# A change to a kernel

A Trainium2 kernel in raw Bass. Each change is traced through the code before it is run; then its result is given, and at the end why.

## The inputs

From the reference program:

~~~python
D_MODEL = 1024
BATCH = 1
SEQ = 256
DEPTH = 1
CHUNK = 64
D_CONV = D_MODEL
CONV_WIDTH = 31
D_SGU = D_MODEL
SGU_BLOCK = 128
SGU_GROUPS = 8
SGU_GROUP_DIM = D_SGU // SGU_GROUPS
D_IN = 2 * D_CONV + 2 * D_SGU + 2 * D_MODEL
SPLITS = (D_CONV, 2 * D_CONV, 2 * D_CONV + 2 * D_SGU, 2 * D_CONV + 2 * D_SGU + D_MODEL)
N_EXPERTS = 32
TOP_K = 4
D_EXPERT = D_MODEL
SWIGLU_LIMIT = 7.0
SWIGLU_ALPHA = 1.702
MOE_BLOCK = 128
LN_EPS = 1e-5
DEEPNORM_ALPHA = float((2 * DEPTH) ** 0.25)
DEEPNORM_BETA = float((8 * DEPTH) ** -0.25)
DEPTH_2 = 2
N_MIXERS = 2
N_POOL_LAYERS = (DEPTH_2 + 1) // 2
N_GDN_LAYERS = DEPTH_2 // 2
PLE_DIM = 256
D_FF = 4 * D_MODEL
POOL_WINDOWS = (2, 4, 8, 16)
N_POOL_GROUPS = len(POOL_WINDOWS)
POOL_GROUP = D_MODEL // N_POOL_GROUPS
GDN_HEADS = 8
GDN_HEAD_DIM = 128
GDN_KEY_DIM = GDN_HEADS * GDN_HEAD_DIM
GDN_VAL_DIM = GDN_HEADS * GDN_HEAD_DIM
GDN_CONV_DIM = 2 * GDN_KEY_DIM + GDN_VAL_DIM
CONV_WIDTH_2 = 4
RMS_EPS = 1e-6
L2_EPS = 1e-6
def setup_inputs(seed=0):
    out = dict(first_inputs(seed))
    for name, value in second_inputs(seed + 1).items():
        if name != "x":
            out[name + "_2"] = value
    return out
def setup_inputs(seed=0):
    import zlib
    import numpy as np
    out = dict(_drawn_inputs(seed))
    spreads = {}
    factors = {'b_mod': 4.473,
     'b_in': 8.0,
     'conv_b': 8.0,
     'ln_a_g': 8.0,
     'ln_a_b': 33.121,
     'b_a': 23.851,
     'ln_v_g': 8.0,
     'ln_v_b': 38.342,
     'b_s': 7.676,
     'b_b': 25.721,
     'b_out': 8.0,
     'b_router': 22.125,
     'b_gu': 8.0,
     'b_dn': 8.0,
     'post2_b': 3.048,
     'pool_b_2': 4.198,
     'gdn_norm_w_2': 25.824,
     'ple_gate_b_2': 8.0}
    for name, (base, spread) in spreads.items():
        noise = np.random.default_rng([zlib.crc32(name.encode()), seed]).standard_normal(out[name].shape)
        drawn = base * np.exp(spread * noise) if base else spread * noise
        out[name] = __import__('jax').numpy.asarray(drawn.astype(out[name].dtype))
    for name, factor in factors.items():
        out[name] = (out[name] * factor).astype(out[name].dtype)
    return out
~~~

## The kernel

This version passes the check below. Parts that the changes do not touch are left out, as marked.

~~~python
from contextlib import ExitStack
import concourse.bass as bass
from concourse import mybir
F32 = mybir.dt.float32
F32R = mybir.dt.float32r
BF16 = mybir.dt.bfloat16
I32 = mybir.dt.int32
ALU = mybir.AluOpType
ACT = mybir.ActivationFunctionType
AX = mybir.AxisListType
P = 128
BANKS = 8
BANK = 512
# ... lines 14 to 18 left out
BLK = 64
# ... lines 20 to 26 left out
def build(nc, A, out):
    S, D = A["x"].shape[1], A["x"].shape[2]
    NT = S // P
    ND = D // P
    NH = D // BANK
    TAPS = A["conv_w"].shape[1]
    PADC = TAPS - 1
    NE = A["w_router"].shape[2]
# ... lines 35 to 37 left out
    ALPHA1 = 2.0 ** 0.25
# ... lines 39 to 47 left out
    with ctx:
        def sb(name, shape, dt=F32):
            return ctx.enter_context(nc.sbuf_tensor(name, shape, dt))
        def sem(name):
            return ctx.enter_context(nc.semaphore(name))
# ... lines 53 to 58 left out
        apad = sb("apad", [P, ND, PADC + S])
        gain_bc = sb("gain_bc", [P, D])
        bias_bc = sb("bias_bc", [P, D])
        g2_bc = sb("g2_bc", [P, D])
        cols = sb("cols", [P, BANK])
        ident = sb("ident", [P, P])
        ones = sb("ones", [P, P])
        minus_half = sb("minus_half", [P, 8])
        before = sb("before", [P, P])
# ... lines 68 to 76 left out
        cond = sb("cond", [P, ND, 32])
        modc = sb("modc", [P, 48])
        sc1p = sb("sc1p", [P, ND])
        sc2p = sb("sc2p", [P, ND])
# ... lines 81 to 86 left out
        top8 = sb("top8", [P, NT, 8])
        rsum = sb("rsum", [P, NT])
        counts = sb("counts", [1, NE], I32)
        gateT = sb("gateT", [NE, S])
# ... lines 91 to 97 left out
        banks = [ctx.enter_context(nc.psum_tensor(f"bank{i}", [P, BANK], F32)) for i in range(BANKS)]
        def a(i, w=1):
            return area[:, i * 2048:(i + w) * 2048]
        def feat(i):
            return a(i).rearrange("p (m t) -> p m t", t=S)
        def tok(i):
            return a(i).rearrange("p (t d) -> p t d", d=D)
        def half(i, j):
            return area[:, i * 2048 + j * 1024:i * 2048 + (j + 1) * 1024].rearrange("p (h d) -> p h d", d=P)
# ... lines 107 to 110 left out
        x_tok = tok(0)
# ... lines 112 to 122 left out
        C = D // BANK
# ... lines 124 to 173 left out
        def split_unit(eng, i, part):
            raw = ring[:, i % RING2, :, :]
            if part == "high":
                eng.wait_ge(w_full[i % RING2], landed_count(PRE + i))
                eng.wait_ge(w_used, PRE + NU * NE + max(i - SPLITS + 1, 0))
                nc.scalar.activation(unit_high(i), raw, ACT.Copy).then_inc(w_high, 1)
            else:
                eng.wait_ge(w_high, i + 1)
                nc.vector.tensor_tensor(unit_low(i), raw, unit_high(i), ALU.subtract).then_inc(w_split, 1)
        class Splitter:
            def __init__(self, eng, part):
                self.eng, self.part, self.next = eng, part, 0
            def below(self, end):
                for i in range(self.next, min(end, len(stream) - PRE)):
                    split_unit(self.eng, i, self.part)
                self.next = max(self.next, end)
        first_group, total = {}, [0]
        def group(name, n, align=None):
            while align is not None and total[0] % BANKS != align:
                total[0] += 1
            first_group[name] = total[0]
# ... lines 195 to 202 stand in the diff
        group("pool_tok", 4)
        for i in range(2):
            if i == 1:
                group("x4T", 4)
# ... lines 207 to 241 left out
        def G(name, i=0):
            return first_group[name] + i
        def bank(g):
            return banks[g % BANKS]
# ... lines 246 to 259 left out
        bank_full = [sem(f"bank_full{i}") for i in range(BANKS)]
        bank_free = [sem(f"bank_free{i}") for i in range(BANKS)]
        def claim(pe, g):
            if used[g] > 1:
                pe.wait_ge(bank_free[g % BANKS], used[g] - 1)
        def full(eng, g):
            eng.wait_ge(bank_full[g % BANKS], used[g])
        def emptied(eng, g):
            eng.wait_ge(bank_free[g % BANKS], used[g])
        def fills(ins, g):
            ins.then_inc(bank_full[g % BANKS], 1)
        def empties(ins, g):
            ins.then_inc(bank_free[g % BANKS], 1)
# ... lines 273 to 278 left out
        root_asked, root_given = sem("root_asked"), sem("root_given")
        x_in = sem("x_in")
        packs_in = sem("packs_in")
        ws_in = sem("ws_in")
# ... lines 283 to 288 stand in the diff
        dve_step = sem("dve_step")
        act_step = sem("act_step")
        conv_step = sem("conv_step")
        cond_ready = sem("cond_ready")
# ... lines 293 to 299 left out
        m_ready = sem("m_ready")
        route_ready = sem("route_ready")
        bgu_ready = sem("bgu_ready")
        areas_free = sem("areas_free")
        moe_pe, moe_dve, moe_act = sem("moe_pe"), sem("moe_dve"), sem("moe_act")
        diag_ready = sem("diag_ready")
# ... lines 306 to 321 left out
        assert c0 <= BANK
# ... lines 323 to 325 left out
        ws_raw, wsT = half(9, 0), half(9, 1)
        mod_row = area[:, 8 * 2048 + 1024:9 * 2048].rearrange("p (r n) -> p r n", n=BANK)
        row8 = area[0:1, 8 * 2048:8 * 2048 + D]
        def col(name, i):
            return cols[:, COL[name] + i:COL[name] + i + 1]
        def rows(v):
            return v.rearrange("(r n) -> r n", n=P)
        window = apad[:, :, :].rearrange("p m t -> p (m t)")[:, 0:len(WINDOWS) * 3 * P]\
            .rearrange("p (g b t) -> p g b t", g=len(WINDOWS), b=3)
        pool_scale_bc, pool_b_row = a(7)[:, 0:D], a(7)[0:1, D:2 * D]
        H = {}
        for name, (i, j) in dict(qkT=(1, 0), kbg=(1, 1), kT=(6, 0), kbT=(6, 1), qT=(7, 0), DT=(7, 1), AT=(8, 0),
                                 X=(8, 1), XT=(9, 0), T=(9, 1), state=(10, 0), g_row=(10, 1)).items():
            H[name] = half(i, j)
        per_head = g2_bc[:, :].rearrange("p (h d) -> p h d", d=P)
# ... lines 341 to 347 stand in the diff
        actT = w6[:, 1024:1536].rearrange("p (j s) -> p j s", s=P)
        y_blk = w6[:, 1536:2048]
        spread = w7[:, 0:256].rearrange("p (t s) -> p t s", s=P)
        spread_T = w7[:, 256:512]
        slots = w3[:, 0:512].rearrange("p (b t s) -> p b t s", b=2, s=2 * BLK)
        xg_o = w7[:, 640:1152].rearrange("p (d s) -> p d s", s=BLK)
        slots_o = w7[:, 1920:2048].rearrange("p (t s) -> p t s", s=BLK)
# ... lines 355 to 358 left out
        b_dn_sb = area[0:NE, 4 * 2048:4 * 2048 + D]
        R = {n: rt[:, i, :, :] for i, n in enumerate(
            ("logits", "above", "equal", "prefix", "tmp", "sel", "ex", "gates", "pos", "tmp2"))}
        s_ = {n: sm[:, i, :, :] for i, n in enumerate(
            ("b", "al", "abs", "sp", "gl", "beta", "g", "last", "eg", "kd", "ssq", "ssk", "sso", "ea", "t0"))}
        class Steps:
# ... lines 365 to 369 left out
            def did(self, eng, where, step):
                e, b = where
                base = self.base + e * self.per
                if isinstance(b, int):
                    eng.wait_ge(self.sem, base + self.main[step])
                else:
                    eng.wait_ge(self.sem, b * self.over_len + (base - self.over_len + self.over[step]))
            def started(self, eng, where, less=0):
                e, b = where
                base = self.base + e * self.per - less
                if isinstance(b, int):
                    eng.wait_ge(self.sem, base + (NBLK - 1) * self.over_len)
                else:
                    eng.wait_ge(self.sem, b * self.over_len + (base - self.over_len))
# ... lines 384 to 392 stand in the diff
                    with eng.Else():
# ... lines 394 to 399 stand in the diff
            def load(n):
                s = slot_of(n)
                if n >= PRE + RING2:
                    sp.wait_ge(w_split, n - PRE - RING2 + 1)
                elif n >= PRE:
                    sp.wait_ge(w_used, PRE + ER * (expert_uses(s) - 1) + s + 1)
                elif n >= RING:
                    sp.wait_ge(w_used, n - RING + 1)
                sp.dma_start(ring[:, s, :, :], stream[n][1]).then_inc(w_full[s], 16)
# ... lines 409 to 417 left out
            for e in range(NE):
                for u in range(NU):
                    n, s = NU * e + u, expert_slot(e, u)
                    if n >= ER:
                        sp.wait_ge(w_used, PRE + n - ER + 1)
                    elif n < RING:
                        sp.wait_ge(w_used, PRE - RING + n + 1)
                    elif n == RING:
                        sp.wait_ge(areas_free, 1)
# ... lines 427 to 433 stand in the diff
            sp.wait_ge(x_ready, 5 * NT)
            sp.dma_start(out[0].rearrange("(t p) d -> p t d", p=P), x_tok).then_inc(out_done, 16)
            sp.wait_ge(out_done, 16)
        @block.gpsimd
        def _(pool):
            n = [0]
            def link(ins):
                n[0] += 1
                ins.then_inc(pool_step, 1)
                pool.wait_ge(pool_step, n[0])
# ... lines 444 to 446 left out
            link(nc.gpsimd.memset(ident[:, :], 0.0))
            masked(ident[:, :], [[-1, P]], 0, 1, ALU.not_equal, 1.0)
            link(nc.gpsimd.memset(ones[:, :], 1.0))
            link(nc.gpsimd.memset(minus_half[:, :], -0.5))
            nc.gpsimd.memset(apad[:, :, 0:PADC], 0.0).then_inc(consts, 1)
            roots = [0]
            def inverse_root(t):
                roots[0] += 1
                pool.wait_ge(root_asked, roots[0])
                nc.gpsimd.tensor_tensor(t, t, minus_half[:, 0:t.shape[1]], ALU.pow).then_inc(root_given, 1)
# ... lines 457 to 484 left out
            nc.gpsimd.memset(top8[:, :, :], 0.0).then_inc(consts, 1)
# ... lines 486 to 504 left out
            load_norm(1)
            norm_root()
            for e in range(4):
                emptied(pool, G("convT", e))
# ... lines 509 to 519 stand in the diff
                masked(near, [[0, 2], [1, P]], 0, -1, ALU.is_ge, 0.0)
                masked(near, [[0, 2], [-1, P]], w - 1, 1, ALU.is_ge, 0.0)
                masked(far, [[-1, P]], w - 1 - P, 1, ALU.is_ge, 0.0)
                link(nc.gpsimd.tensor_scalar(window[:, gi, 0, 0:w], window[:, gi, 0, 0:w], float(w), None, ALU.mult))
                link(nc.gpsimd.tensor_tensor(window[:, gi, 0, 0:w], window[:, gi, 0, 0:w], inv_pos[:, 0:w], ALU.mult))
                for b in range(2):
                    link(nc.gpsimd.tensor_tensor(window[:, gi, b, :], window[:, gi, b, :], ident[:, :],
# ... lines 527 to 531 left out
            load((a(6).rearrange("p (g k d) -> p g k d", g=4, k=2),
                  A["pool_w_2"][0].rearrange("g (k p) d -> p g k d", p=P)),
                 (pool_scale_bc, A["pool_scale_2"][0:1, :].to_broadcast([P, D])),
                 (pool_b_row, A["pool_b_2"][0].rearrange("(o g) d -> o (g d)", o=1)),
                 (alog_bc[:, :], A["gdn_a_log_2"][0:1, :].to_broadcast([P, HEADS])),
                 (dt_bc[:, :], A["gdn_dt_bias_2"][0:1, :].to_broadcast([P, HEADS])),
                 (normw_bc[:, :], A["gdn_norm_w_2"][0:1, :].to_broadcast([P, P])),
# ... lines 539 to 564 left out
        def _(pe):
            mm = nc.tensor.matmul
            owed = [False]
            def settle(ins):
                if owed[0]:
                    ins.then_inc(w_used, 1)
                    owed[0] = False
# ... lines 572 to 583 left out
            def feature_major(name, gname, xT, n_slab, first=0):
                n0 = first_unit[name]
                for s in range(n_slab):
                    u = [unit_ready(n0 + 2 * s), unit_ready(n0 + 2 * s + 1)]
                    for q in range(2):
                        g = G(gname, 2 * (first + s) + q)
                        claim(pe, g)
                        for m in range(2):
                            for k in range(ND):
                                c = (2 * q + m) * P
                                ins = mm(bank(g)[:, m * S:(m + 1) * S], u[k // UK][:, k % UK, c:c + P],
                                         xT[:, k, :], start=k == 0, stop=k == ND - 1)
                                settle(ins)
                                if q == 1 and m == 1 and k == UK - 1:
                                    ins.then_inc(w_used, 1)
                        fills(ins, g)
                    owed[0] = True
            def token_major(name, gname, lhs, n_slab, bias=None):
                n0 = first_unit[name]
                for s in range(n_slab):
                    u = [unit_ready(n0 + 2 * s), unit_ready(n0 + 2 * s + 1)]
                    for t in range(NT):
                        g = G(gname, NT * s + t)
                        claim(pe, g)
                        if bias is not None:
                            mm(bank(g)[:, :], ones[0:1, :], bias[0:1, BANK * s:BANK * (s + 1)],
                               start=True, stop=False)
                        for k in range(ND):
                            ins = mm(bank(g)[:, :], lhs(k, t), u[k // UK][:, k % UK, :],
                                     start=k == 0 and bias is None, stop=k == ND - 1)
                            settle(ins)
                            if t == NT - 1 and k == UK - 1:
                                ins.then_inc(w_used, 1)
                        fills(ins, g)
                    owed[0] = True
# ... lines 619 to 672 left out
            def tokens_of(xT):
                return lambda k, t: xT[:, k, t * P:(t + 1) * P]
# ... lines 675 to 688 left out
            def to_tokens(gname, src, wait=None):
                for hf in range(NH):
                    for t in range(NT):
                        if wait:
                            wait(hf)
                        transposed(G(gname, NT * hf + t),
                                   [(src[:, 4 * hf + m, t * P:(t + 1) * P], m * P) for m in range(4)])
# ... lines 696 to 745 left out
            to_tokens("convT", feat(3))
# ... lines 747 to 749 left out
            for q in range(4):
                g = G("mix", q)
                claim(pe, g)
                for m in range(2):
                    gr = 2 * q + m
                    for t in range(NT):
                        o = bank(g)[:, m * S + t * P:m * S + (t + 1) * P]
                        mm(o, ones[0:1, :], b_s_row[0:1, gr * P:(gr + 1) * P], start=True, stop=False)
                        ins = mm(o, vt[:, t, gr * P:(gr + 1) * P], wsT[:, gr, :], start=False, stop=True)
                fills(ins, g)
            for q in range(4):
                emptied(pe, G("mix", q))
            feature_major("w_b", "w_b", feat(5), C)
            to_features("yaT", tok(8), xn_ready, NT)
# ... lines 764 to 794 stand in the diff
            sel = R["sel"]
            mm(bank(g)[:, 0:NE], before[:, :], sel[:, 0, :], start=True, stop=True)
            mm(bank(g)[:, NE:2 * NE], before[:, :], sel[:, 1, :], start=True, stop=False)
            mm(bank(g)[:, NE:2 * NE], ones[:, :], sel[:, 0, :], start=False, stop=True)
            mm(bank(g)[0:1, 2 * NE:3 * NE], ones[:, 0:1], sel[:, 0, :], start=True, stop=False)
            ins = mm(bank(g)[0:1, 2 * NE:3 * NE], ones[:, 0:1], sel[:, 1, :], start=False, stop=True)
            fills(ins, g)
            pe.wait_ge(route_ready, 3)
            transposed(G("gateT"), [(gate_of[:, t, 0:NE], t * P) for t in range(NT)])
            for q in range(4):
                emptied(pe, G("h2_tok", q))
            emptied(pe, G("pos"))
            bX, bG, bU, bT = banks[4], banks[5], banks[6], banks[7]
            def step(ins):
                ins.then_inc(moe_pe, 1)
            def gather_pair(bk, p, dh):
                for d in range(UK):
                    for t in range(NT):
                        ins = mm(bk[:, d * P:(d + 1) * P], h2_tok[:, t, (UK * dh + d) * P:(UK * dh + d + 1) * P],
                                 slots[:, p, t, :], start=t == 0, stop=t == NT - 1)
                step(ins)
# ... lines 816 to 856 left out
            def down(w, last):
                for n, v in enumerate(DN_ORDER):
# ... lines 859 to 862 left out
                    for k in range(2):
                        for hf in range(2):
                            c = k * D + hf * BANK
                            ins = mm(bT[hf * BLK:(hf + 1) * BLK, :], actT[:, 2 * i + k, fh * BLK:(fh + 1) * BLK],
# ... lines 867 to 871 left out
            def scatter(st, y, last=False):
                for t in range(NT):
                    for hf in range(2):
                        ins = mm(banks[2 * t + hf][:, :], st[hf * BLK:(hf + 1) * BLK, t * P:(t + 1) * P],
                                 y[hf * BLK:(hf + 1) * BLK, :], start=False, stop=last)
                        if last:
                            fills(ins, G("moe", 2 * t + hf))
                        if t == 0 and hf == 0:
                            first = ins
                if not last:
# ... lines 882 to 893 stand in the diff
                t, hf = i // NH, i % NH
                ins = mm(banks[i][:, :], gateT[:, t * P:(t + 1) * P], b_dn_sb[:, hf * BANK:(hf + 1) * BANK],
                         start=True, stop=False)
            step(ins)
            def overflow(w):
                DV.did(pe, w, "slots1")
                AC.started(pe, w, less=1)
                gather(slots_o)
                gate_up_bias()
                DV.did(pe, w, "tokens")
                gate_and_up(w, xg_o, False)
                AC.started(pe, w)
                scatter(spread_T, y_blk)
                spread_transposed(w, spread)
                activation_T(w, 0, bG)
                activation_T(w, 1, bU)
                down(w, False)
            def last_block(w):
                pair, j = w[0] // 2, w[0] % 2
                DV.started(pe, w)
                gate_up_bias()
                gate_and_up(w, xg[:, pair % 2, :, j * BLK:(j + 1) * BLK], True)
                AC.started(pe, w)
                scatter(spread_T, y_blk).then_inc(w_used, 1)
                DV.did(pe, w, "next_slots1")
                gather_pair(bX, (pair + 1) % 2, j)
                activation_T(w, 0, bG)
                activation_T(w, 1, bU)
# ... lines 922 to 928 stand in the diff
            for t in range(NT):
                pe.wait_ge(x_ready, t + 1)
                for gi in range(4):
                    g = G("pooled", gi)
                    if t == 0:
                        claim(pe, g)
                    for m in range(2):
                        o = bank(g)[:, m * S + t * P:m * S + (t + 1) * P]
                        fs = slice((2 * gi + m) * P, (2 * gi + m + 1) * P)
                        ins = mm(o, x_tok[:, t, fs], window[:, gi, t, :], start=True, stop=t == 0)
                        if t == 1:
                            ins = mm(o, x_tok[:, 0, fs], window[:, gi, 2, :], start=False, stop=True)
                    if t == NT - 1:
                        fills(ins, g)
            pe.wait_ge(scaled, 3)
            pw = a(6).rearrange("p (g k d) -> p g k d", g=4, k=2)
            pooled = feat(8)
            for hf in range(NH):
# ... lines 947 to 1123 left out
        def _(act):
            f = nc.scalar.activation
            n = [0]
            def link(ins):
                n[0] += 1
                ins.then_inc(act_step, 1)
                act.wait_ge(act_step, n[0])
# ... lines 1131 to 1165 left out
            pairs("hT", lambda m, ps: f(feat(1)[:, m, :], ps, ACT.Identity, bias=modc[:, m:m + 1],
                                        scale=sc1p[:, m:m + 1]))
            pairs("a_gate", lambda m, ps: f(feat(3)[:, m, :], ps, ACT.Sigmoid, bias=col("b_in", ND + m)))
            for s in range(C):
                for t in range(NT):
                    g = G("v", NT * s + t)
                    full(act, g)
                    empties(f(tok(4)[:, t, s * BANK:(s + 1) * BANK], bank(g)[:, :], ACT.Gelu), g)
            def modulation_row(r):
                g = G("mod2", r)
                full(act, g)
                empties(f(mod_row[:, r, :], bank(g)[:, :], ACT.Copy), g)
            pairs("u", lambda m, ps: f(feat(5)[:, m, :], ps, ACT.Gelu, bias=col("b_in", 2 * ND + m)), (0, 1))
            modulation_row(0)
            pairs("u", lambda m, ps: f(feat(5)[:, m, :], ps, ACT.Gelu, bias=col("b_in", 2 * ND + m)), (2, 3))
            pairs("g_a", lambda m, ps: f(feat(6)[:, m, :], ps, ACT.Sigmoid, bias=col("b_in", 4 * ND + m)), (0, 1))
            modulation_row(1)
            pairs("g_a", lambda m, ps: f(feat(6)[:, m, :], ps, ACT.Sigmoid, bias=col("b_in", 4 * ND + m)), (2, 3))
            pairs("g_b", lambda m, ps: f(feat(7)[:, m, :], ps, ACT.Sigmoid, bias=col("b_in", 5 * ND + m)))
            for hf in range(NH):
                for t in range(NT):
                    g = G("convT", NT * hf + t)
                    full(act, g)
# ... lines 1189 to 1207 stand in the diff
                PE.did(act, w, "spread_T")
                f(st, banks[4][:, 0:S], ACT.Copy).then_inc(moe_act, 1)
                if isinstance(w[1], int):
                    act.wait_ge(w_used, PRE + (w[0] + 1) * NU)
                else:
# ... lines 1213 to 1219 stand in the diff
                g = G("pooled", q)
                full(act, g)
                empties(f(feat(8)[:, 2 * q:2 * q + 2, :], bank(g)[:, :].rearrange("p (m t) -> p m t", m=2),
                          ACT.Copy), g)
            def copy_high(gname):
                for q in range(4):
                    g = G(gname, q)
                    full(act, g)
                    f(feat_r(X_HIGH)[:, 2 * q:2 * q + 2, :], bank(g)[:, :].rearrange("p (m t) -> p m t", m=2),
                      ACT.Copy).then_inc(x_high, 1)
            def ffn(i):
# ... lines 1231 to 1235 left out
                empties(f(area[:, 8 * 2048 + 512:8 * 2048 + 1024], bank(g)[:, :], ACT.Copy), g)
                for s in range(NH):
# ... lines 1238 to 1296 left out
            f(s_["sp"], s_["abs"], ACT.Ln, bias=1.0).then_inc(gdn_act, 1)
# ... lines 1298 to 1307 left out
            def decay_columns(n_):
                dve_gave()
                link(f(s_["eg"][:, n_, :], s_["g"][:, n_, :], ACT.Exp))
                f(s_["kd"][:, n_, :], s_["kd"][:, n_, :], ACT.Exp).then_inc(gdn_act, 1)
# ... lines 1312 to 1315 left out
            for n_ in range(NT):
# ... lines 1317 to 1320 left out
                f(H["g_row"], H["g_row"], ACT.Exp).then_inc(gdn_act, 1)
# ... lines 1322 to 1340 left out
                for q in range(2):
                    g = G(f"oT.{n_}", q)
                    full(act, g)
                    f(tok_r(2)[:, n_, q * BANK:(q + 1) * BANK], bank(g)[:, :], ACT.Copy).then_inc(x_high, 1)
# ... lines 1345 to 1347 left out
        def _(dve):
            v = nc.vector
            n = [0]
            def link(ins):
                n[0] += 1
                ins.then_inc(dve_step, 1)
                dve.wait_ge(dve_step, n[0])
# ... lines 1355 to 1359 left out
            def piece_stats(src, t, hf):
                link(v.bn_stats(stats[:, t, hf, :], src[:, t, hf * BANK:(hf + 1) * BANK]))
            def moments():
                for t in range(NT):
                    n[0] += 1
                    v.bn_aggr(mv[:, t, :], stats[:, t, :, :].rearrange("p a b -> p (a b)")).then_inc(dve_step, 1)
                dve.wait_ge(dve_step, n[0])
# ... lines 1367 to 1382 left out
            def layer_norm(x, ready=None, after=lambda t: None):
# ... lines 1384 to 1386 left out
                for t in range(NT):
                    n[0] += 1
                    v.scalar_tensor_tensor(x[:, t, :], x[:, t, :], mv[:, t, 0:1], gain_bc[:, :],
                                           ALU.subtract, ALU.mult).then_inc(dve_step, 1)
                dve.wait_ge(dve_step, n[0])
# ... lines 1392 to 1399 left out
            def tick(s, k=1):
                dve.sem_inc(s, k)
# ... lines 1402 to 1424 left out
            v.tensor_scalar(sc1p[:, :], modc[:, 8:16], 1.0, None, ALU.add).then_inc(mod1_ready, 1)
# ... lines 1426 to 1456 left out
            v.tensor_scalar(sc2p[:, :], modc[:, 32:40], 1.0, None, ALU.add).then_inc(mod2_ready, 1)
# ... lines 1458 to 1464 left out
            for q in range(4):
                g = G("mix", q)
                full(dve, g)
                empties(v.tensor_tensor(feat(5)[:, 2 * q:2 * q + 2, :],
# ... lines 1469 to 1474 stand in the diff
                for i in range(r):
                    link(v.tensor_copy(bgu_tmp[ps, 0:1024], src))
                    link(v.tensor_tensor(bgu_res[ps, cs], src, bgu_tmp[ps, 0:1024], ALU.subtract))
                    src = bgu_res[ps, cs]
                link(v.tensor_copy(bgu_parts[ps, cs], src))
            for nm, i in (("w_b", 7), ("w_a", 6)):
                for q in range(4):
                    emptied(dve, G("g_b" if nm == "w_b" else "g_a", q))
                    g = G(nm, q)
                    full(dve, g)
                    for m in range(2):
                        mi = 2 * q + m
                        ins = v.scalar_tensor_tensor(feat(i)[:, mi, :], bank(g)[:, m * S:(m + 1) * S],
                                                     col("b_b" if nm == "w_b" else "b_a", mi), feat(i)[:, mi, :],
# ... lines 1489 to 1491 left out
                    empties(ins, g)
                    if nm == "w_b" or q < 2:
                        if nm == "w_b" and q == 0:
                            dve.wait_ge(late_in, 64)
                        k = q if nm == "w_b" else 4 + q
                        bias_thirds(k // 2, k % 2)
                    if nm == "w_a":
                        emptied(dve, g)
                        emptied(dve, G("w_b", q))
                        v.tensor_tensor(feat(6)[:, 2 * q:2 * q + 2, :], feat(6)[:, 2 * q:2 * q + 2, :],
                                        feat(7)[:, 2 * q:2 * q + 2, :], ALU.add).then_inc(m_ready, 1)
            dve.wait_ge(consts, 2)
            link(v.reciprocal(inv_pos[:, :], inv_pos[:, :]))
# ... lines 1505 to 1521 stand in the diff
                highs[0] += 1
                dve.wait_ge(x_high, highs[0])
                full(dve, g)
                empties(v.tensor_tensor(dst, bank(g)[:, :].rearrange("p (m t) -> p m t", m=dst.shape[1])
# ... lines 1526 to 1529 left out
            def residual(gname, alpha, between=lambda hf: None):
                last = None
                for hf in range(NH):
                    between(hf)
                    for t in range(NT):
                        g = G(gname, NT * hf + t)
                        full(dve, g)
                        xs = x_tok[:, t, hf * BANK:(hf + 1) * BANK]
                        empties(v.scalar_tensor_tensor(xs, xs, alpha, bank(g)[:, :], ALU.mult, ALU.add), g)
                        if last:
                            emptied(dve, last[0])
                            piece_stats(x_tok, *last[1:])
# ... lines 1542 to 1558 stand in the diff
            L = R["logits"]
            def per_token(c):
                return c.to_broadcast([P, NT, NE])
            empties(v.tensor_tensor(L, bank(g)[:, 0:NT * NE].rearrange("p (t e) -> p t e", t=NT),
                                    router_bc[:, :].unsqueeze(1).to_broadcast([P, NT, NE]), ALU.add), g)
            emptied(dve, g)
            for t in range(NT):
                n[0] += 1
                v.max(top8[:, t, :], L[:, t, :]).then_inc(dve_step, 1)
            dve.wait_ge(dve_step, n[0])
            link(v.tensor_tensor(R["tmp"], L, per_token(top8[:, :, 0:1]), ALU.subtract))
            tick(route_ready)
            fourth = per_token(top8[:, :, TOPK - 1:TOPK])
            link(v.tensor_tensor(R["above"], L, fourth, ALU.is_gt))
            link(v.tensor_tensor(R["equal"], L, fourth, ALU.is_equal))
            link(v.tensor_reduce(rsum[:, :], R["above"], AX.X, ALU.add))
            for t in range(NT):
                n[0] += 1
                v.tensor_tensor_scan(R["prefix"][:, t, :], R["equal"][:, t, :], R["equal"][:, t, :], 0.0,
                                     ALU.add, ALU.bypass).then_inc(dve_step, 1)
            dve.wait_ge(dve_step, n[0])
# ... lines 1580 to 1583 left out
            dve.wait_ge(moe_act, 1)
# ... lines 1585 to 1592 left out
            empties(v.scalar_tensor_tensor(R["pos"], bank(g)[:, 0:2 * NE].rearrange("p (t e) -> p t e", t=NT), 1.0,
                                           R["sel"], ALU.add, ALU.mult), g)
            emptied(dve, g)
            link(v.tensor_scalar(place[:, :, 0:NE], R["pos"], -1.0, None, ALU.add))
# ... lines 1597 to 1614 left out
            def limited(w):
                PE.did(dve, w, "gate_up")
                step(v.tensor_scalar(g_min, banks[5][:, :], LIMIT, None, ALU.min))
                step(v.tensor_scalar(u_clip, banks[6][:, :], LIMIT, -LIMIT, ALU.min, ALU.max))
            def gated(w):
                AC.did(dve, w, "sigmoid")
                step(v.tensor_tensor(g_act, g_min, g_sig, ALU.mult))
                DV.did(dve, w, "gated")
                for i in range(2):
                    cs = slice(i * 256, (i + 1) * 256)
                    step(v.scalar_tensor_tensor(e_act[:, cs], u_clip[:, cs], 1.0, g_act[:, cs], ALU.add, ALU.mult))
            def copy_act_T(w):
                for i, bk in enumerate((banks[5], banks[6])):
                    PE.did(dve, w, f"act_T{i}")
                    step(v.tensor_copy(actT[:, 2 * i:2 * i + 2, :],
                                       bk[:, 0:256].rearrange("p (j s) -> p j s", s=P)))
            for e in range(3):
                for t in range(NT):
                    n[0] += 1
                    v.tensor_scalar(slots[:, e // 2, t, e % 2 * BLK:(e % 2 + 1) * BLK], slot_row[:, 0, 0, :],
# ... lines 1635 to 1653 stand in the diff
                e, b = w
                PE.started(dve, w)
                find_slots(slots_o, e, b)
                find_spread(spread, e, b)
                PE.did(dve, w, "gathered")
# ... lines 1659 to 1662 left out
            def last_block(w):
                e = w[0]
                pair, j = e // 2, e % 2
                PE.started(dve, w)
                find_slots(slots[:, (e + 3) // 2 % 2, :, (e + 3) % 2 * BLK:((e + 3) % 2 + 1) * BLK], e + 3, 0)
                find_spread(spread, e, 0)
                limited(w)
                gated(w)
                PE.did(dve, w, "next_gathered")
# ... lines 1672 to 1678 stand in the diff
                    g = G("moe", 2 * t + hf)
                    full(dve, g)
                    cs = slice(hf * BANK, (hf + 1) * BANK)
                    empties(v.tensor_tensor(ytmp[:, t, cs], bank(g)[:, :], g2_bc[:, cs], ALU.mult), g)
                    emptied(dve, g)
                    link(v.scalar_tensor_tensor(x_tok[:, t, cs], x_tok[:, t, cs], ALPHA1, ytmp[:, t, cs],
                                                ALU.mult, ALU.add))
                    piece_stats(x_tok, t, hf)
            layer_norm(x_tok, x_ready)
# ... lines 1688 to 1693 left out
            residual("pool_tok", ALPHA2)
            layer_norm(x_tok, x_ready)
            def ffn(i):
# ... lines 1697 to 1701 left out
                for s in range(NH):
                    for t in range(NT):
# ... lines 1704 to 1706 left out
                        cs = slice(s * BANK, (s + 1) * BANK)
# ... lines 1708 to 1726 left out
                dve.wait_ge(alpha_done, NT * NH * (i + 1))
# ... lines 1728 to 1741 left out
            for s in range(6):
# ... lines 1743 to 1747 left out
                for j in range(GTAPS):
                    for m in range(4):
# ... lines 1750 to 1756 left out
                        ins.then_inc(dve_step, 1)
                    dve.wait_ge(dve_step, n[0])
# ... lines 1759 to 1798 left out
            link(v.scalar_tensor_tensor(s_["sp"], s_["al"], 0.0, s_["sp"], ALU.max, ALU.add))
# ... lines 1800 to 1817 left out
            for n_ in range(NT):
# ... lines 1819 to 1827 left out
                for q in range(2):
# ... lines 1829 to 1832 left out
                    for i in range(4):
# ... lines 1834 to 1837 left out
                        if i < 3:
                            n[0] += 1
                            ins.then_inc(dve_step, 1)
                    dve.wait_ge(dve_step, n[0])
# ... lines 1842 to 1898 left out
                for c in range(2):
# ... lines 1900 to 1909 left out
                    if 2 * n_ + c < 3:
                        for q in range(2):
# ... lines 1912 to 1917 left out
                            else:
                                for i in range(4):
# ... lines 1920 to 1924 left out
                                    if i < 3:
                                        n[0] += 1
                                        ins.then_inc(dve_step, 1)
                                dve.wait_ge(dve_step, n[0])
# ... lines 1929 to 1946 left out
                for q in range(2):
                    cs = slice(q * BANK, (q + 1) * BANK)
# ... lines 1949 to 1952 left out
def kernel(**inputs):
# ... lines 1954 to 1957 left out
    arrays, A = {}, {}
    for name, value in inputs.items():
        array = np.ascontiguousarray(value)
        arrays[f"in_{name}"] = array
        A[name] = nc.dram_tensor(f"in_{name}", array.shape, mybir.dt.from_np(array.dtype), kind="ExternalInput").ap()
# ... lines 1963 to 1966 left out
~~~

## The check

Each version is built for the chip and then run in the instruction-level simulator with its race detector on. The run must end, and the outputs must be finite and agree with the reference within bounds. A version can fail by a data race, a semaphore race, a deadlock, NaN or inf, wrong values, a read of memory that it has not written, or a refusal by the build. The simulator fills memory that was never written with NaN and refuses most reads of bytes that still belong to an earlier tile. The race detector takes semaphore waits and drains, with what follows from them, as order. Queue order serves between TensorE's matmuls and transposes, except in the row-tile case below; on another engine it does not order a compute instruction's write after an earlier compute instruction's read, whatever the distance. It also counts as data races, when nothing orders them, two engines on one PSUM bank and 32-partition quadrant, reads included; two matmuls from different row tiles of one tiling mode into one bank and quadrant; and two Pool instructions in which different Q7 cores both read or both write the same 16 partitions, the cores being counted from each operand's start partition. A wait on an engine's compute instruction covers its earlier compute instructions. Most reads of SBUF or PSUM bytes last written under another tensor's name are refused, padding included.

## Change 1, to the kernel above

~~~diff
--- before.py
+++ after.py
@@ -195,8 +195,8 @@
             total[0] += n
         for name, n in (("cols", 1), ("wsT", 2), ("mod1", 1), ("mod1T", 1), ("hT", 4), ("a_gate", 4), ("a_val", 4), ("v", 4),
                         ("mod2", 2), ("u", 4), ("g_a", 4), ("g_b", 4), ("mod2T", 2), ("convT", 4), ("mix", 4),
-                        ("w_b", 4), ("yaT", 4), ("w_a", 4), ("w_out", 4), ("y_tok", 4), ("h2T", 4),
-                        ("router", 1), ("h2_tok", 4), ("g2_bc", 2), ("pos", 1), ("gateT", 1)):
+                        ("w_b", 4), ("yaT", 4), ("w_a", 4), ("gates_bc", 4), ("w_out", 4), ("h2T", 4),
+                        ("router", 1), ("h2_tok", 4), ("pos", 1), ("gateT", 1)):
             group(name, n)
         group("moe", 4, align=0)
         group("pooled", 4)
@@ -283,6 +283,8 @@
         rows_in = sem("rows_in")
         bc_in = sem("bc_in")
         bc_used = sem("bc_used")
+        b_out_in = sem("b_out_in")
+        g1_ready = sem("g1_ready")
         late_in = sem("late_in")
         consts = sem("consts")
         pool_step = sem("pool_step")
@@ -341,7 +343,8 @@
         H["kb"], H["qdT"], H["wT"], H["M"], H["u"], H["o"] = H["qkT"], H["kT"], H["kbT"], H["kbT"], H["T"], H["DT"]
         w3, w6, w7 = a(3), a(6), a(7)
         h2_tok = tok(2)
-        g2_diag = half(8, 0)
+        gate_diag = apad[:, :, :].rearrange("p m t -> p (m t)")[:, 0:2 * D].rearrange("p (h d) -> p h d", d=P)
+        g1_bc, b_out_bc = a(8)[:, 0:D], a(8)[:, D:2 * D]
         xg = a(1).rearrange("p (b d s) -> p b d s", b=2, s=2 * BLK)
         g_min, g_sig, g_act = w3[:, 512:1024], w3[:, 1024:1536], w3[:, 1536:2048]
         u_clip, e_act = w6[:, 0:512], w6[:, 512:1024]
@@ -384,9 +387,11 @@
         PE = Steps(moe_pe, PE_MAIN, PE_OVER, 3)
         DV = Steps(moe_dve, DVE_MAIN, DVE_OVER, 2)
         AC = Steps(moe_act, ACT_MAIN, ACT_OVER, 1)
-        def experts(eng, steps, overflow, last_block):
+        def token_count(eng, e):
+            return eng.value_load(counts[0:1, e:e + 1], min_val=0, max_val=S)
+        def experts(eng, steps, overflow, last_block, first_count):
             for e in range(NE):
-                n_tok = eng.value_load(counts[0:1, e:e + 1], min_val=0, max_val=S)
+                n_tok = first_count if e == 0 else token_count(eng, e)
                 with eng.Fori(1, NBLK) as b:
                     with eng.If(n_tok - b * BLK > 0):
                         overflow((e, b))
@@ -394,6 +399,7 @@
                         steps.started(eng, (e, b))
                         eng.sem_inc(steps.sem, steps.over_len)
                 last_block((e, 0))
+        FIRST = [b for b in range(BANKS // 2, BANKS) if b != G("gateT") % BANKS][:2]
         block = ctx.enter_context(nc.Block())
         @block.sync
         def _(sp):
@@ -427,7 +433,7 @@
                     elif n == RING + 2:
                         sp.wait_ge(w_used, PRE)
                     elif n == RING + 3:
-                        full(sp, G("g2_bc", 1))
+                        emptied(sp, G("w_out", 3))
                     sp.dma_start(eslot[s], expert_source(u, e)).then_inc(w_full[s], 16)
             for n in range(PRE, len(stream)):
                 load(n)
@@ -509,11 +515,15 @@
                 emptied(pool, G("mix", e))
             load(*[(bgu_raw[NE * r:NE * (r + 1), :], A["b_gu"][0]) for r in range(3)],
                  (b_dn_sb, A["b_dn"][0]))
+            for q in range(4):
+                emptied(pool, G("yaT", q))
+            pool.dma_start(b_out_bc, A["b_out"][0:1, :].to_broadcast([P, D])).then_inc(b_out_in, 16)
             norm_root()
             load_norm(2)
             norm_root()
             pool.wait_ge(conv_ready, 1)
             pool.wait_ge(bgu_ready, 1)
+            full(pool, G("gates_bc", 3))
             for gi, w in enumerate(WINDOWS):
                 near, far = window[:, gi, 0:2, :], window[:, gi, 2, :]
                 link(nc.gpsimd.memset(window[:, gi, :, :], 1.0 / w))
@@ -764,31 +774,30 @@
             for q in range(4):
                 emptied(pe, G("yaT", q))
             feature_major("w_a", "w_a", feat(2), C)
+            pe.wait_ge(diag_ready, 1)
+            for q in range(4):
+                g = G("gates_bc", q)
+                claim(pe, g)
+                for i in range(4):
+                    ins = mm(bank(g)[:, i * P:(i + 1) * P], ones[:, :], gate_diag[:, 4 * q + i, :],
+                             start=True, stop=True)
+                    settle(ins)
+                fills(ins, g)
             pe.wait_ge(m_ready, 4)
-            feature_major("w_out", "w_out", feat(6), C)
-            to_tokens("y_tok", feat(7), wait=lambda hf: (emptied(pe, G("w_out", 2 * hf)),
-                                                         emptied(pe, G("w_out", 2 * hf + 1))))
+            token_major("w_out", "w_out", tokens_of(feat(6)), C)
             to_features("h2T", tok(3), xn_ready, 2 * NT)
-            for q in range(4):
-                emptied(pe, G("h2T", q))
             h2T = feat(1)
             pe.wait_ge(rows_in, 64)
             g = G("router")
             claim(pe, g)
             for t in range(NT):
                 for k in range(ND):
+                    if t == 0 and k % 2 == 0:
+                        emptied(pe, G("h2T", k // 2))
                     ins = mm(bank(g)[:, t * NE:(t + 1) * NE], h2T[:, k, t * P:(t + 1) * P], w_router[:, k, :],
                              start=k == 0, stop=k == ND - 1)
             fills(ins, g)
             to_tokens("h2_tok", h2T)
-            pe.wait_ge(diag_ready, 1)
-            for q in range(2):
-                g = G("g2_bc", q)
-                claim(pe, g)
-                for i in range(4):
-                    ins = mm(bank(g)[:, i * P:(i + 1) * P], ones[:, :], g2_diag[:, 4 * q + i, :],
-                             start=True, stop=True)
-                fills(ins, g)
             pe.wait_ge(route_ready, 2)
             g = G("pos")
             claim(pe, g)
@@ -882,12 +891,10 @@
                     step(ins)
                 return first
             pe.wait_ge(moe_dve, 1)
-            assert all(G("g2_bc", q) % BANKS not in (4, 6) for q in range(2)) and G("gateT") % BANKS not in (4, 6)
+            first_count = token_count(pe, 0)
             for dh in range(2):
-                gather_pair((bX, bU)[dh], 0, dh)
+                gather_pair(banks[FIRST[dh]], 0, dh)
             emptied(pe, G("gateT"))
-            for q in range(2):
-                emptied(pe, G("g2_bc", q))
             pe.wait_ge(route_ready, 4)
             pe.wait_ge(bgu_ready, 1)
             for i in range(4):
@@ -922,7 +929,7 @@
                 DV.did(pe, w, "next_tokens")
                 spread_transposed(w, spread)
                 down(w, True)
-            experts(pe, PE, overflow, last_block)
+            experts(pe, PE, overflow, last_block, first_count)
             pe.wait_ge(moe_act, AC.base + NE * AC.per)
             scatter(spread_T, y_blk, last=True)
             pe.wait_ge(windows_ready, 1)
@@ -1189,19 +1196,29 @@
                     empties(f(tok(8)[:, t, hf * BANK:(hf + 1) * BANK], bank(g)[:, :], ACT.Copy), g)
             pairs("yaT", lambda m, ps: f(feat(2)[:, m, :], ps, ACT.Silu, bias=col("ln_a_b", m),
                                          scale=col("ln_a_g", m)))
+            for q in range(4):
+                g = G("gates_bc", q)
+                full(act, g)
+                if q < 2:
+                    for i in range(4):
+                        emptied(act, G("yaT", i))
+                    empties(f(g1_bc[:, q * BANK:(q + 1) * BANK], bank(g)[:, :], ACT.Copy), g)
+                else:
+                    empties(f(g2_bc[:, (q - 2) * BANK:(q - 1) * BANK], bank(g)[:, :], ACT.Copy), g)
             act.wait_ge(mod2_ready, 1)
             act.wait_ge(bgu_ready, 1)
             pairs("h2T", lambda m, ps: f(feat(1)[:, m, :], ps, ACT.Identity, bias=modc[:, 24 + m:25 + m],
-                                         scale=sc2p[:, m:m + 1]))
+                                         scale=sc2p[:, m:m + 1]), (0, 2))
+            f(cond[:, 0, 0:1], minus_half[:, 0:1], ACT.Exp)
+            act.wait_ge(route_ready, 1)
+            for t in range(NT):
+                ins = f(R["ex"][:, t, :], R["tmp"][:, t, :], ACT.Exp)
+            ins.then_inc(moe_act, 1)
             for hf in range(NH):
                 for t in range(NT):
                     g = G("h2_tok", NT * hf + t)
                     full(act, g)
                     empties(f(h2_tok[:, t, hf * BANK:(hf + 1) * BANK], bank(g)[:, :], ACT.Copy), g)
-            act.wait_ge(route_ready, 1)
-            for t in range(NT):
-                ins = f(R["ex"][:, t, :], R["tmp"][:, t, :], ACT.Exp)
-            ins.then_inc(moe_act, 1)
             def act_block(w, st, y):
                 DV.did(act, w, "gate_min")
                 f(g_sig, g_min, ACT.Sigmoid, scale=SWIGLU).then_inc(moe_act, 1)
@@ -1213,7 +1230,8 @@
                     PE.did(act, w, "down")
                 f(y, banks[7][:, :], ACT.Copy).then_inc(moe_act, 1)
             act.wait_ge(route_ready, 4)
-            experts(act, AC, lambda w: act_block(w, spread_T, y_blk), lambda w: act_block(w, spread_T, y_blk))
+            experts(act, AC, lambda w: act_block(w, spread_T, y_blk), lambda w: act_block(w, spread_T, y_blk),
+                    token_count(act, 0))
             late = Splitter(act, "high")
             late.below(2)
             for q in range(4):
@@ -1469,6 +1487,13 @@
                                         bank(g)[:, :].rearrange("p (m t) -> p m t", m=2),
                                         feat(5)[:, 2 * q:2 * q + 2, :], ALU.mult), g)
             tick(areas_free)
+            for m in range(2 * ND):
+                c = 16 + m if m < ND else 32 + m
+                n[0] += 1
+                v.tensor_scalar(gate_diag[:, m, :], ident[:, :], modc[:, c:c + 1], None, ALU.mult)\
+                    .then_inc(dve_step, 1)
+            dve.wait_ge(dve_step, n[0])
+            tick(diag_ready)
             def bias_thirds(r, hf):
                 ps, cs = slice(NE * r, NE * (r + 1)), slice(hf * 1024, (hf + 1) * 1024)
                 src = bgu_raw[ps, cs]
@@ -1505,17 +1530,15 @@
             tick(bgu_ready)
             link(v.memset(place[:, :, :], -1.0))
             link(v.memset(gate_of[:, :, :], 0.0))
-            dve.wait_ge(m_ready, 4)
-            for q in range(4):
-                g = G("w_out", q)
-                full(dve, g)
-                for m in range(2):
-                    mi = 2 * q + m
-                    ins = v.tensor_scalar(feat(7)[:, mi, :], bank(g)[:, m * S:(m + 1) * S], col("b_out", mi),
-                                          modc[:, 16 + mi:17 + mi], ALU.add, ALU.mult)
-                    if m == 0:
-                        link(ins)
-                empties(ins, g)
+            dve.wait_ge(b_out_in, 16)
+            for q in range(2):
+                emptied(dve, G("gates_bc", q))
+            link(v.tensor_tensor(b_out_bc, b_out_bc, g1_bc, ALU.mult))
+            for t in range(NT):
+                n[0] += 1
+                v.scalar_tensor_tensor(x_tok[:, t, :], x_tok[:, t, :], ALPHA1, b_out_bc, ALU.mult, ALU.add)\
+                    .then_inc(dve_step, 1)
+            dve.wait_ge(dve_step, n[0])
             late = Splitter(dve, "low")
             highs = [0]
             def low_part(g, dst, high):
@@ -1542,17 +1565,31 @@
                         last = g, t, hf
                 emptied(dve, last[0])
                 piece_stats(x_tok, *last[1:])
-            residual("y_tok", ALPHA1)
+            gated_y = a(7)
+            for hf in range(NH):
+                cs = slice(hf * BANK, (hf + 1) * BANK)
+                for t in range(NT):
+                    i = NT * hf + t
+                    g, y = G("w_out", i), gated_y[:, i * BANK:(i + 1) * BANK]
+                    full(dve, g)
+                    empties(v.tensor_tensor(y, bank(g)[:, :], g1_bc[:, cs], ALU.mult), g)
+                    emptied(dve, g)
+                    link(v.tensor_tensor(x_tok[:, t, cs], x_tok[:, t, cs], y, ALU.add))
+                    piece_stats(x_tok, t, hf)
             layer_norm(x_tok, after=lambda t: [piece_stats(x_tok, t, hf) for hf in range(NH)])
             normalise(tok(3), x_tok, xn_ready)
-            for m in range(ND):
-                n[0] += 1
-                v.tensor_scalar(g2_diag[:, m, :], ident[:, :], modc[:, 40 + m:41 + m], None, ALU.mult)\
-                    .then_inc(dve_step, 1)
-            dve.wait_ge(dve_step, n[0])
-            tick(diag_ready)
-            link(v.memset(w6[:, :], 0.0))
-            link(v.memset(w7[:, :], 0.0))
+            for q in (1, 3):
+                g = G("h2T", q)
+                full(dve, g)
+                for m in range(2):
+                    mi = 2 * q + m
+                    ins = v.tensor_scalar(feat(1)[:, mi, :], bank(g)[:, m * S:(m + 1) * S], sc2p[:, mi:mi + 1],
+                                          modc[:, 24 + mi:25 + mi], ALU.mult, ALU.add)
+                    if m == 0:
+                        link(ins)
+                empties(ins, g)
+            link(v.memset(y_blk, 0.0))
+            link(v.memset(spread_T, 0.0))
             g = G("router")
             full(dve, g)
             dve.wait_ge(rows_in, 64)
@@ -1635,19 +1672,16 @@
                                     place[:, t, e:e + 1], None, ALU.is_equal).then_inc(dve_step, 1)
             dve.wait_ge(dve_step, n[0])
             tick(moe_dve)
+            first_count = token_count(dve, 0)
             g = G("gateT")
             full(dve, g)
             empties(v.tensor_copy(gateT[:, :], bank(g)[0:NE, 0:S]), g)
             emptied(dve, g)
             tick(route_ready)
-            for q in range(2):
-                g = G("g2_bc", q)
-                full(dve, g)
-                empties(v.tensor_copy(g2_bc[:, q * BANK:(q + 1) * BANK], bank(g)[:, :]), g)
             for dh in range(2):
                 dve.wait_ge(moe_pe, 1 + dh)
                 link(v.tensor_copy(xg[:, 0, UK * dh:UK * (dh + 1), :],
-                                   banks[(4, 6)[dh]][:, :].rearrange("p (d s) -> p d s", s=2 * BLK)))
+                                   banks[FIRST[dh]][:, :].rearrange("p (d s) -> p d s", s=2 * BLK)))
             link(v.tensor_copy(expert_sel[:, :], expert_hot[:, 0:1].to_broadcast([96, BLK])))
             tick(moe_dve)
             def overflow(w):
@@ -1672,7 +1706,7 @@
                 copy_tokens(xg[:, (pair + 1) % 2, UK * j:UK * (j + 1), :])
                 expert_row(e + 1)
                 copy_act_T(w)
-            experts(dve, DV, overflow, last_block)
+            experts(dve, DV, overflow, last_block, first_count)
             ytmp = tok(4)
             for t in range(NT):
                 for hf in range(NH):
~~~

### Trace

1. The hunks in order.
- Groups: `y_tok` and `g2_bc` go, `gates_bc` (4) enters after `w_a`.
- Semaphores `b_out_in` and `g1_ready` are new.
- `gate_diag` takes the first 2048 columns of `apad`; `g1_bc` and `b_out_bc` take the halves of a(8).
- `experts` takes `first_count`; `FIRST` picks two PSUM banks.
- Sync: load RING+3 waits on `emptied(w_out,3)`.
- Pool: `b_out` DMA behind yaT; windows wait for `full(gates_bc,3)`.
- PE: `gates_bc` matmuls, token-major `w_out`, router waits per h2T pair, early count load, gathers into `FIRST`.
- ACT: evacuates `gates_bc`, takes h2T pairs 0 and 2, dummy Exp into `cond`, exps before h2_tok.
- DVE: `gate_diag`, bias folded into `x_tok`, `gated_y` in a(7), h2T pairs 1 and 3, smaller memsets, no g2 copy.

2. Group numbers, taking the printed list as starting at 0: hT 5-8, mod2T 35-36, convT 37-40, mix 41-44, w_b 45-48, yaT 49-52, w_a 53-56, gates_bc 57-60, w_out 61-64, h2T 65-68, router 69, h2_tok 70-73, pos 74, gateT 75, moe 80-83. The old list ended gateT at 77 and moe also began at 80, so later banks are unchanged. The gap grows from 78-79 to 76-79. `used` is built in lines left out; it already had to handle skipped numbers.

3. `FIRST`: gateT is bank 3, so the list is [4,5]. Bank 4 last held h2T 3, which PE waits to see emptied before the router's k=6. Bank 5 held the router, emptied before route_ready moves. Banks 6, 7, 0, 1 (h2_tok) and 2 (pos) are waited on. DVE copies gateT from bank 3 while PE writes 4 and 5: disjoint. After the gathers, bank 5 is reused by `gate_up_bias`; both the overflow and last-block paths wait moe_dve at or beyond base 2, ticked after both linked copies. Closed.

4. `gate_diag`: 16*128 = 2048 columns, and `apad` has 8*(30+256) = 2288. Could the convolution still read `apad`? DVE writes after full mix 3; PE filled mix after transposing all of feat(3), the convolution's output. Pool's windows wait `full(gates_bc,3)`, after PE's last read. Columns: m=0..7 gives modc 16..23, m=8..15 gives 40..47, the old values. modc 32:40 is consumed just earlier for sc2p; the writes themselves are in lines left out. The 16 writes are waited on by dve_step before `tick(diag_ready)`. The aliases of `bgu_tmp` and `bgu_res` are in lines left out, so an overlap with `apad` or `g2_bc` cannot be tested.

5. `gates_bc` on PE: ones times diagonal puts the gate row on all partitions, q=0,1 for g1, q=2,3 for g2. Each 128-column piece starts and stops alone, so cleared has_written bits harm nothing: the Trainium skill (PSUM) says only bits are cleared, not data. `settle` at q=0,i=0 pays w_a's last w_used; `fills` is on i=3, another instruction. ACT writes g2_bc at (q-2)*512..(q-1)*512: 0..512, then 512..1024. DVE reads g2_bc much later, after `dve.wait_ge(moe_act, 1)`, a later ACT instruction.

6. a(8): PE's yaT transposes read tok(8). ACT writes g1_bc after full gates_bc, later in PE order; Pool's DMA waits yaT emptied. The halves 0:1024 and 1024:2048 are disjoint. DVE waits `b_out_in` 16 and both g1 banks emptied before multiplying. Sync overwrites this area at RING+3 at the earliest, after w_out 3 emptied, which is DVE's last g1_bc read.

7. Could Pool's new wait starve a root? DVE's normalise of tok(8) must feed yaT, and none is visible after mix, while Pool already waited mix emptied before this `norm_root`. So the next root is the residual norm's, asked after w_out. Pool issues the DMA first. The bgu load that DVE awaits as `late_in` is issued before the new wait. No cycle.

8. Token-major w_out: slab s, token t goes to group 61+2s+t; DVE reads `G("w_out", NT*hf+t)` in the same order 0,1,2,3. w_used rises once at t=1,k=3 and once by settlement, two per slab as in feature_major. The last one is owed to a later matmul; the body of `to_features` is left out. Values: ALPHA1*x + b_out*g1 + (m@w)*g1 equals the old form. Does `x_tok` change too early? Its use for hT is DVE's own and lies far back, before later linked DVE instructions.

9. a(7) as `gated_y`: 4*512 = 2048 columns. The removed `dve.wait_ge(m_ready, 4)` ordered DVE's adds reading feat(7). The later `link(v.reciprocal(...))` waits on a later DVE instruction, which covers those adds. PE's w_out reads feat(6), not 7. Each y is waited on through `emptied` before its add, and each add is linked before bn_stats.

10. h2T split: banks 1 and 3 to ACT, 2 and 4 to DVE; output columns of feat(1) are disjoint. DVE computes PSUM*sc2p + modc[24+mi], the same affine map; both pointer scalars are fp32, so they share a dtype, as the Trainium skill (VectorE) asks. Router waits at k=0,2,4,6 cover features 2q and 2q+1.

11. ACT now waits route_ready 1 before emptying h2_tok. PE can still fill h2_tok: banks 6, 7, 0 were emptied by DVE (w_out 1..3), bank 1 by ACT's h2T 0, already done. DVE needs only the router group to tick. The dummy Exp writes `cond`, whose modulation matmuls precede; minus_half reaches ACT through Pool's root, DVE, xn_ready and PE.

12. Memsets: first scatter reads only `spread_T` and `y_blk`, both still zeroed: w7[256:512] and w6[1536:2048]. w_out's matmuls on feat(6) are done by then. u_clip, e_act and actT are written in printed lines before use. `find_spread`'s body is left out.

13. Counts: the pos bank is emptied before the place step, so its count row is read by then; its copy is in lines left out. PE loads after moe_dve 1, DVE after its own waits, ACT after route_ready 4 as before. Loop e=0 reuses the value; 1..31 load afresh.

14. No fault follows from the printed lines. The riskiest access is `gate_diag` over `apad`, closed before by full mix and after by `full(pool, G("gates_bc", 3))`. Next is reuse of a(7), closed by the later linked DVE instructions. Remaining doubt sits in hidden aliases and the dropped zeroing. The forecast is that the version passes.

Verdict before the run: it passes the check (chance of passing: 82 in 100).

### Result

The version passed the check. It also gave the right result on a Trainium2 chip.

## Why change 1 passed

A near version failed with a data race:

~~~text
RaceCondition: Single-core race (core 0)
WRITE(top8) without proper synchronization with prior op WRITE(top8) which is Activation instruction #87, but this WRITE is only synchronized with Activation instructions through #86.
Prior Instruction I-14695 : ACT Activation out=[dt.float32@top8_set:[[16, 128], [1, 1]]] in=[dt.float32@minus_half_set:[[8, 128], [1, 1]], 0, 1, 0] func=ActivationFunctionType.Exp 
Current Instruction I-17485 : DVE Max wait:S[bank_free5]>=9 out=[dt.float32@top8_set:[[16, 128], [1, 8]]] in=[dt.float32@rt_set:[[640, 128], [1, 32]]]  update:S[dve_step]++1
~~~

From that version to this one:

~~~diff
--- before.py
+++ after.py
@@ -1210,5 +1210,5 @@
             pairs("h2T", lambda m, ps: f(feat(1)[:, m, :], ps, ACT.Identity, bias=modc[:, 24 + m:25 + m],
                                          scale=sc2p[:, m:m + 1]), (0, 2))
-            f(top8[:, 0, 0:1], minus_half[:, 0:1], ACT.Exp)
+            f(cond[:, 0, 0:1], minus_half[:, 0:1], ACT.Exp)
             act.wait_ge(route_ready, 1)
             for t in range(NT):
~~~

The fragile point is the added warm-up `f(cond[:, 0, 0:1], minus_half[:, 0:1], ACT.Exp)`. It carries no increment and its result is not used as data, but it still writes SBUF, so its target must be free of unordered accesses.

The near version wrote `top8[:, 0, 0:1]` there. The message pairs I-14695, that Exp, with I-17485, the DVE Max. The Max waits on `bank_free5` at 9. Its order reaches ACT only through #86, likely the last ACT evacuation of `h2T`, which the PE router matmuls waited for. The Exp is #87, so nothing the Max has waited for covers it. `ins.then_inc(moe_act, 1)` comes later on ACT, and DVE waits for `moe_act` only after the Max.

With `cond` as target, no printed later instruction reads or writes those bytes. The lines that fill and read `cond` are left out. Its modulation use likely precedes `h2T`, because `modc` already feeds the `h2T` bias and scale.

The deciding rule is the stated race detector's: two writes by different engines need a wait that covers the first one. The message applies it. The VectorE engine's own FIFO orders nothing on ACT.

The trace in hindsight. Step 11 decided the tied risk in one clause: "The dummy Exp writes `cond`, whose modulation matmuls precede". The count in step 2 holds: the router is group 69, on bank 5, and is that bank's ninth use, which agrees with the message's `bank_free5` at 9.

Step 14 ranked `gate_diag` and a(7) as riskiest and passed over the warm-up write. Step 11 did not test whether a DVE wait covers that write.

Steps 4, 8, 12 and 13 rested in part on left-out lines and said so. Step 6's "at the earliest", step 7's reading of which root comes next, and step 11's order of the `cond` matmuls also rested on them, without saying so. The pass settles these doubts for the simulator, and the chip result was right as well.

To carry over. When a dummy activation with no increment is added, treat its output as a real write: check that every other access to those bytes, its own engine's included, is ordered before it, or follows a wait or an explicit drain that covers that very instruction.
